# A change to a kernel

A Trainium2 kernel in raw Bass for eight cores. Each change is traced through the code before it is run; then its result is given, and at the end why.

## The inputs

From the reference program:

~~~python
D_MODEL = 1024
BATCH = 1
SEQ = 1024
DEPTH = 2
N_MIXERS = 4
HEAD_DIM = 64
N_HEADS = D_MODEL // HEAD_DIM
D_FF = 4 * D_MODEL
Q_BLOCK = 128
ROPE_THETA = 500000.0
ROT_DIM = HEAD_DIM // 4
RMS_EPS = 1e-6
NEG_INF = -1e30
FORCE_SCORE = 1e9
POOL_WINDOWS = (2, 4, 8, 16)
POOL_GROUP = D_MODEL // len(POOL_WINDOWS)
CONV_WIDTH = 3
NSA_KV_HEADS = 4
NSA_GROUP = N_HEADS // NSA_KV_HEADS
CMP_BLOCK = 32
CMP_STRIDE = 16
SLC_BLOCK = 64
SLC_TOPK = 16
WIN = 512
CMP_HIDDEN = 256
kernel_name = "hybrid_fox_pool_conv_nsa_trunk"
~~~

The reference program's inputs, by name, type and shape, before any split over the cores:

~~~text
x: float32 [1, 1024, 1024]
positions: int32 [1024]
l0_norm_mix: float32 [1024]
l0_fox_w_qkv: float32 [1024, 3072]
l0_fox_w_f: float32 [1024, 16]
l0_fox_b_f: float32 [16]
l0_fox_w_o: float32 [1024, 1024]
l0_norm_mlp: float32 [1024]
l0_mlp_w1: float32 [1024, 4096]
l0_mlp_w2: float32 [4096, 1024]
l1_norm_mix: float32 [1024]
l1_pool_w: float32 [4, 256, 256]
l1_pool_scale: float32 [1024]
l1_norm_mlp: float32 [1024]
l1_mlp_w1: float32 [1024, 4096]
l1_mlp_w2: float32 [4096, 1024]
l2_norm_mix: float32 [1024]
l2_conv_w_in: float32 [1024, 3072]
l2_conv_w: float32 [3, 1024]
l2_conv_w_out: float32 [1024, 1024]
l2_norm_mlp: float32 [1024]
l2_mlp_w1: float32 [1024, 4096]
l2_mlp_w2: float32 [4096, 1024]
l3_norm_mix: float32 [1024]
l3_nsa_w_in: float32 [1024, 2608]
l3_nsa_cmp_pe_k: float32 [32, 64]
l3_nsa_cmp_w1_k: float32 [2048, 256]
l3_nsa_cmp_w2_k: float32 [256, 64]
l3_nsa_cmp_pe_v: float32 [32, 64]
l3_nsa_cmp_w1_v: float32 [2048, 256]
l3_nsa_cmp_w2_v: float32 [256, 64]
l3_nsa_w_o: float32 [1024, 1024]
l3_norm_mlp: float32 [1024]
l3_mlp_w1: float32 [1024, 4096]
l3_mlp_w2: float32 [4096, 1024]
final_norm: float32 [1024]
~~~

## The kernel

This version passes the check below. Parts that the changes do not touch are left out, as marked.

~~~python
from contextlib import ExitStack
import numpy as np
import concourse.bass as bass
from concourse import mybir
F32 = mybir.dt.float32
F32R = mybir.dt.float32r
ACT = mybir.ActivationFunctionType
ALU = mybir.AluOpType
CORES = 8
T = 1024
D = 1024
P = 128
KD = D // P
HEADS = 16
HD = 64
PAIRS = HEADS // 2
FF = 4096
NF = FF // P
WINDOWS = (2, 4, 8, 16)
HALO = max(WINDOWS)
OWN = T // CORES
QN = OWN + HALO
Q2 = 2 * QN
# ... lines 24 to 31 stand in the diff
SCALE = HD ** -0.5
EPS = 1e-6
# ... lines 34 to 40 stand in the diff
STAT_AT = 14
O_EARLY = 2
O_AHEAD = 5
O_LAST = 4
GROUP = HALF // P
STACK = (slice(0, HALO), slice(32, 32 + HALO), slice(64, 64 + HALO))
# ... lines 47 to 55 left out
FIRST_LIMIT = 8
FIRST_AHEAD = 2
UP1_AHEAD = 15
TAIL_AHEAD = 8
def unit_order():
# ... lines 61 to 69 stand in the diff
        order += [("dn0", j, part) for part in range(NF // KD)]
        if j == POOL_AT:
            order.append(("pool", 0))
    order.append(("pool", 1))
    order += [("up1", c, kk) for kk in range(KPAIRS) for c in range(FIRST_GROUPS)]
    for c in range(FIRST_GROUPS, GROUPS):
        order += [("up1", c, kk) for kk in range(KPAIRS)]
        if c > FIRST_GROUPS:
            order += [("dn1", (c - FIRST_GROUPS - 1) * GROUP + i) for i in range(GROUP)]
    order += [("dn1", f) for f in range((GROUPS - FIRST_GROUPS - 1) * GROUP, NF)]
    return order
UNITS = unit_order()
U = {name: n for n, name in enumerate(UNITS)}
FIRST_B = U["o", 0]
UP1_ORDER = [name for name in UNITS if name[0] == "up1"]
def build(nc, weights, w_vg, x_t, x_own, b_f, gains, pool_scale, key_cols, mask, tri_in, ident_in, band_in, band_halo_in,
          gain_out, out):
    ctx = ExitStack()
    with ctx:
        def sem(name):
            return ctx.enter_context(nc.semaphore(name))
        base = (nc.sbuf_base + 31) // 32 * 32
        ctx.enter_context(nc.sbuf_tensor("arena", [P, ARENA // 4], F32))
        def at(name, shape, dt, off):
            return nc.alloc_sbuf_tensor_at(name, shape, dt, offset=base + off)
# ... lines 95 to 107 left out
        xr = at("residual", [P, KD * QN], F32, 7 * KB)
        sq_r = at("residual_squares", [P, KD * QN], F32, 7 * KB + 4608)
        GT = NT * HEADS
        tri, gate_z, gate_l, gate_a, gate_e = (at(n, [P, GT], F32, 7 * KB + 512 * i) for i, n in enumerate(
            ("lower_triangle", "gate_z", "gate_l", "gate_a", "gate_earlier")))
        keys_sb = at("key_cols", [P, 2 * NT], F32, 7 * KB + 2560)
        bf_sb = at("b_f", [P, HEADS], F32, 7 * KB + 2624)
# ... lines 115 to 121 stand in the diff
        RA = 112 * KB
        LP = 144 * KB
        x_stage = [at(f"x_stage{k}", [P, T], F32, LP + 4 * KB * k) for k in range(KD)]
        vg_raw = at("w_vg_raw", [P, KD * VG], F32, RA)
# ... lines 126 to 132 stand in the diff
        q_sb = [at(f"queries{i}", [P, QN], F32, HT + 576 * i) for i in range(2)]
        SC = HT + 4608
        sum_tmp = at("sum_tmp", [P, NT * Q2 // 2], F32, SC)
        max_all = at("max_all", [P, Q2], F32, SC + 4608)
        rstd_row = at("rstd_row", [P, QN], F32, SC + 5760)
# ... lines 138 to 141 left out
        idle_in = at("idle_operand", [P, HALF], F32, SC + 1024)
# ... lines 143 to 154 left out
        y_nat = at("y_nat", [P, D], F32, HT + 4 * KB)
        S2 = 198 * KB
# ... lines 157 to 159 left out
        z_stack = [at(f"pool_z_halo_parts{g}", [STACKED, 2 * P], F32R, off) for g, off in enumerate(
            (S2 + 1152, S2 + 3200, S2 + 6400, 1536))]
        y_sq = at("y_squares", [P, HALF], F32, S2)
        st_row = at("rstd_own_row", [P, QN], F32, S2 + 5760)
        st_ms = at("own_mean_square", [P, QN], F32, 1536)
# ... lines 165 to 180 stand in the diff
        ident_s, mask_s, gains_s, bf_s, tri_s = (sem(n) for n in ("ident_in", "mask_in", "gains_in", "bf_in", "tri_in"))
        keys_s, pscale_s, band_s, band_halo_s, xr_s, gout_s = (sem(n) for n in (
            "keys_in", "pscale_in", "band_in", "band_halo_in", "residual_in", "gain_row_in"))
# ... lines 184 to 189 stand in the diff
        consts_ready, e_zeroed, masked = sem("consts_ready"), sem("e_zeroed"), sem("masked")
        xg_hi, xg_lo, sq_done, sq_added = sem("xg_hi"), sem("xg_lo"), sem("sq_done"), sem("sq_added")
        stat_full, ms_done, rt_done, newton, rstd_done = (sem(n) for n in ("stat_full", "ms_done", "rt_done", "newton",
                                                                            "rstd_done"))
        diag_done, row_full, row_done = sem("diag_done"), sem("row_full"), sem("row_done")
        gate_step, gate_act = sem("gate_step"), sem("gate_act")
        col_full, ncol_done = sem("col_full"), sem("ncol_done")
        proj_full = sem("proj_full")
        v_done = sem("v_done")
        scale_done, k_done = sem("scale_done"), sem("k_done")
        q_half_done, q_step = sem("q_half_done"), sem("q_step")
        s_full, s_used, idle_ready = sem("s_full"), sem("s_used"), sem("idle_ready")
        max_step, max_done, sub_done, exp_done = sem("max_step"), sem("max_done"), sem("sub_done"), sem("exp_done")
        sum_step, sum_full, inv_done = sem("sum_step"), sem("sum_full"), sem("inv_done")
        pv_full, o_done, o_hi_done, o_lo_done = sem("pv_full"), sem("o_done"), sem("o_hi_done"), sem("o_lo_done")
        o_full, dn0_full, z_full = sem("o_full"), sem("dn0_full"), sem("z_full")
        x1_step, x2_step, x3_done = sem("x1_step"), sem("x2_step"), sem("x3_done")
        h_hi, h_lo, g_hi, g_lo, m_hi, m_lo = (sem(n) for n in ("h_hi", "h_lo", "g_hi", "g_lo", "m_hi", "m_lo"))
        sq1_step, sq2_done, sq2_added, sq3_done = (sem(n) for n in ("sq1_step", "sq2_done", "sq2_added", "sq3_done"))
        o_stat, dn0_stat, pool_stat = sem("o_stat"), sem("dn0_stat"), sem("pool_stat")
        inv1_step, inv3_step = sem("inv1_step"), sem("inv3_step")
        up_full, up_half, up_sum, up_relu, up_sq, hid_hi, hid_lo = (sem(n) for n in (
            "up_full", "up_half", "up_sum", "up_relu", "up_sq", "hid_hi", "hid_lo"))
        stacks_zeroed = sem("stacks_zeroed")
        z_hi_done, z_lo_done, z_twice_done, band_hi_done, band_lo_done, pooled = (sem(n) for n in (
            "z_hi_done", "z_lo_done", "z_twice_done", "band_hi_done", "band_lo_done", "pooled"))
        nat_full, nat_done = sem("nat_full"), sem("nat_done")
        relu1, sq1, turned, hid1_hi, hid1_lo = (sem(n) for n in ("relu1", "relu1_squared", "turned", "hid1_hi", "hid1_lo"))
        dn_full, y_sum, ss_done, fin_step, fin_rt = (sem(n) for n in ("dn_full", "y_sum", "ss_done", "fin_step", "fin_rt"))
        y_gain, y_done = sem("y_gain"), [sem(f"y_done{i}") for i in range(2)]
        y_out = [sem(f"y_out{i}") for i in range(2)]
        block = ctx.enter_context(nc.Block())
# ... lines 222 to 234 stand in the diff
                proj_banks.append(K1_BANK)
            elif name[0] == "v":
                proj_banks.append(LATER_V_BANKS[name[2]])
            else:
                proj_banks.append(9 - next(b for b in reversed(proj_banks) if b in (4, 5)))
        def proj_bank(n):
            return proj_banks[n]
        PV_BANKS, SUM_BANKS = [6] * (PAIRS - 1) + [4], [6] * (PAIRS - 1) + [5]
        def score_psum(t, half):
            return bank(t // 2 % 2 * 2 + half)[:, t % 2 * QN:(t % 2 + 1) * QN]
# ... lines 245 to 253 left out
        SS = VG + 16
        def xr_cols(j, first=0):
# ... lines 256 to 261 left out
        def used(u):
            name = UNITS[u]
            what = name[0]
            if what in "vkq":
                last = {"v": ("v", name[1], NT - 1), "k": ("k", name[1], 1), "q": name}[what]
                return proj_full, PROJ[last] + 1
            if what == "o":
                return o_full, name[1] + 1
            if what == "up0":
                return up_full, name[1] // 2 + 1
            if what == "dn0":
                parts = NF // KD - 1
                return (dn0_used, parts * name[1] + name[2] + 1) if name[2] < parts else (dn0_full, name[1] + 1)
            if what == "pool":
                return z_full, 2 * name[1] + 2
            if what == "up1":
                return up1_used, UP1_ORDER.index(name) + 1
            return dn1_used, name[1] + 1
        def split_limits():
# ... lines 281 to 291 left out
            limits["up1", FIRST_GROUPS - 1] = limits["first"] + FIRST_AHEAD
            for c in range(FIRST_GROUPS, GROUPS):
                limits["up1", c] = U["up1", c, KPAIRS - 1] + 1 + UP1_AHEAD
            limits["up1", GROUPS - 1] = U["dn1", (GROUPS - FIRST_GROUPS - 1) * GROUP] + TAIL_AHEAD
            for c in range(GROUPS - FIRST_GROUPS, GROUPS):
                limits["tail", c] = limits["up1", GROUPS - 1] + GROUP * (c - GROUPS + FIRST_GROUPS + 1)
            limits["tail", GROUPS - 1] = len(UNITS)
            return limits
        LIMIT = split_limits()
        @block.sync
# ... lines 302 to 321 stand in the diff
                        sp.wait_ge(proj_full, len(proj))
                    elif b < RING_B:
                        sp.wait_ge(pv_full, PAIRS)
                    else:
                        sp.wait_ge(*used(u - RING_B))
                    s = w_in_b[b % RING_B]
                sp.dma_start(slot_of(u)[0][:, :], weights[u]).then_inc(s, 16)
            for n, (k, c0, c1) in enumerate(X_PIECES):
                sp.dma_start(x_stage[k][:, c0:c1], x_t[k][:, c0:c1]).then_inc(x_in[n], 16)
                if k:
                    c = slice(k * VG, (k + 1) * VG)
                    sp.dma_start(vg_raw[:, c], w_vg[k]).then_inc(vg_in[k], 16)
            load_unit(0)
            sp.dma_start(ident[:, :], ident_in).then_inc(ident_s, 16)
            sp.dma_start(mask_sb[:, :], mask).then_inc(mask_s, 16)
            sp.dma_start(bf_sb[:, :], b_f.to_broadcast([P, HEADS])).then_inc(bf_s, 16)
            sp.dma_start(keys_sb[:, :], key_cols).then_inc(keys_s, 16)
            sp.dma_start(tri[:, :], tri_in).then_inc(tri_s, 16)
            sp.dma_start(pscale_sb[:, :], pool_scale).then_inc(pscale_s, 16)
            sp.dma_start(band[:, :], band_in).then_inc(band_s, 16)
            sp.dma_start(band_halo[:, :], band_halo_in).then_inc(band_halo_s, 16)
            for u in range(1, RING_A):
                load_unit(u)
            for u in range(RING_A, len(UNITS)):
                load_unit(u)
                if u == RING_A + 1:
                    sp.wait_ge(ncol_done, 1)
                    sp.dma_start(xr[:, :], x_own).then_inc(xr_s, 16)
                if u == U["up1", FIRST_GROUPS, 0]:
                    sp.wait_ge(dn0_full, KD)
                    sp.dma_start(gain_row[:, :], gain_out.to_broadcast([P, D])).then_inc(gout_s, 16)
            for i in range(2):
                sp.wait_ge(y_done[i], 1)
                sp.dma_start(out[:, i * HALF:(i + 1) * HALF], y_nat[:, i * HALF:(i + 1) * HALF]).then_inc(y_out[i], 16)
            for i in range(2):
                sp.wait_ge(y_out[i], 16)
        @block.gpsimd
        def _(gp):
            gp.memset(ones[:, :], 1.0).then_inc(consts_ready, 1)
            gp.memset(idle_in[:, :], 1.0).then_inc(idle_ready, 1)
            gp.memset(gate_e[:, 0:HEADS], 0.0).then_inc(e_zeroed, 1)
            for p in range(PAIRS):
                gp.wait_ge(max_step, 3 * p + 3)
                gp.partition_all_reduce(max_all[:, :], max_tmp[p % 2][:, 0:Q2], P, bass.bass_isa.ReduceOp.max).then_inc(max_done, 1)
# ... lines 366 to 380 left out
                else:
                    gp.wait_ge(sq2_added, j - 1)
                gp.wait_ge(sq2_done, j + 1)
                gp.tensor_tensor(sq_r[:, 0:QN], sq_r[:, 0:QN], sq_r[:, j * QN:(j + 1) * QN], ALU.add).then_inc(sq2_added, 1)
# ... lines 385 to 392 stand in the diff
        @block.scalar
        def _(act):
            split_at = [0]
            def split_until(n):
                for u in range(split_at[0], min(n, len(UNITS))):
                    raw, _, hi = slot_of(u)
                    split_wait(act, u)
                    act.activation(hi[:, :], raw[:, :], ACT.Copy).then_inc(w_hi, 1)
                    split_at[0] = u + 1
            def root(i, n, ms, rt):
                act.wait_ge(ms_done, i + 1)
                act.activation(rt[:, 0:n], ms[:, 0:n], ACT.Sqrt).then_inc(rt_done, 1)
            def v_part(q, t):
                n = PROJ["v", q, t]
# ... lines 407 to 415 stand in the diff
                act.wait_ge(proj_full, n + 1)
                act.activation(k_sb[:, c * HALF:(c + 1) * HALF], bank(proj_bank(n)), ACT.Copy).then_inc(k_done, 1)
            def q_halves(p):
                n = PROJ["q", p]
# ... lines 420 to 422 left out
                act.activation(q_half[:, :], ps[:, proj_bank(n) * HALF + QN:proj_bank(n) * HALF + Q2], ACT.Copy).then_inc(q_half_done, 1)
            act.dma_start(gain_sb[:, :], gains).then_inc(gains_s, 16)
            act.dma_start(vg_raw[:, 0:VG], w_vg[0]).then_inc(vg_in[0], 16)
# ... lines 426 to 428 left out
            for n, (k, c0, c1) in enumerate(X_PIECES):
                act.wait_ge(x_in[n], 16)
                act.activation(xg[:, k * T + c0:k * T + c1], x_stage[k][:, c0:c1], ACT.Copy, scale=gain_sb[:, k:k + 1]).then_inc(xg_hi, 1)
                if n == 0 or k:
                    c = slice(k * VG, (k + 1) * VG)
                    act.wait_ge(vg_in[k], 16)
                    act.activation(vg_hi[:, c], vg_raw[:, c], ACT.Copy).then_inc(vg_hi_done, 1)
# ... lines 436 to 446 left out
            act.activation(gate_l[:, :], gate_z[:, :], ACT.Abs).then_inc(gate_act, 1)
# ... lines 448 to 452 left out
            act.activation(rstd_row[:, :], bank(6)[:, 2 * P - QN:2 * P], ACT.Copy).then_inc(row_done, 1)
# ... lines 454 to 464 left out
            def attn_out(pair):
                act.wait_ge(o_done, pair + 1)
                act.activation(o_t[:, pair * Q2:pair * Q2 + QN], o_f32[:, :], ACT.Copy).then_inc(o_hi_done, 1)
            def probs(p, h):
                act.wait_ge(sub_done, 2 * p + h + 1)
                c = slice(h * NT * Q2 // 2, (h + 1) * NT * Q2 // 2)
                act.activation(logit[p % 2][:, c], logit[p % 2][:, c], ACT.Exp).then_inc(exp_done, 1)
# ... lines 472 to 496 left out
            k_part(2, 1)
            for p in range(2, PAIRS):
                act.wait_ge(pv_full, p - 1)
                for t in range(NT):
# ... lines 501 to 527 stand in the diff
                    attn_out(p)
            for j in range(KD):
                split_until(LIMIT["o", j])
                act.wait_ge(x1_step, 2 * j + 2)
                act.activation(h_t[:, j * Q2:j * Q2 + QN], xr[:, xr_cols(j)], ACT.Copy, scale=gain_sb[:, KD + j:KD + j + 1]).then_inc(h_hi, 1)
            def hid_part(i):
                act.wait_ge(up_sq, i + 1)
                act.activation(tokens3(hid, Q2, 2 * i, 2 * i + 2, 0, QN), act_sb[i % 3][:, :].rearrange("p (b n) -> p b n", n=QN),
                               ACT.Copy).then_inc(hid_hi, 1)
            act.activation(fin[:, 6:7], ones[:, 0:1], ACT.Sqrt).then_inc(consts_ready, 1)
            for i in range(NF // 2):
# ... lines 539 to 542 left out
                act.activation(half_sb[i % 2][:, :].rearrange("p (b n) -> p b n", n=QN), up_banks(i)[1], ACT.Copy).then_inc(up_half, 1)
# ... lines 544 to 552 left out
            def z_part(g):
# ... lines 554 to 556 left out
                act.activation(z_stack[g][STACK[0], :], halo, ACT.Copy).then_inc(z_hi_done, 1)
                act.activation(z_hi[:, g * 2 * P:(g + 1) * 2 * P], own, ACT.Copy).then_inc(z_hi_done, 1)
                act.wait_ge(z_hi_done, 2 * g + 1)
                act.activation(z_stack[g][STACK[2], :], z_stack[g][STACK[0], :].bitcast(F32), ACT.Copy).then_inc(z_twice_done, 1)
# ... lines 561 to 575 left out
            for c in BAND_HALVES:
                act.activation(band_hi[:, c], band[:, c], ACT.Copy, scale=pool_rstd[:, 0:1]).then_inc(band_hi_done, 1)
                if c.start == 0:
                    act.wait_ge(stacks_zeroed, len(WINDOWS) + 1)
                    for r in STACK[0:2]:
                        act.activation(band_stack[r, :], band_halo[:, :], ACT.Copy, scale=pool_rstd[0:HALO, 1:2]).then_inc(band_hi_done, 1)
# ... lines 582 to 616 left out
            for b in range(2):
                act.wait_ge(y_sum, b + 1)
                act.activation(y_sq[:, :], y_nat[:, b * HALF:(b + 1) * HALF], ACT.Square, accum_out=fin[:, b:b + 1]).then_inc(ss_done, 1)
# ... lines 620 to 625 left out
            act.activation(y_nat[:, 0:HALF], y_nat[:, 0:HALF], ACT.Copy, scale=fin[:, 6:7]).then_inc(y_done[0], 1)
        @block.vector
        def _(dve):
            split_at = [0]
            def split_until(n):
                for u in range(split_at[0], min(n, len(UNITS))):
                    raw, lo, hi = slot_of(u)
                    dve.wait_ge(w_hi, u + 1)
                    dve.tensor_tensor(lo[:, :], raw[:, :], hi[:, :].bitcast(F32), ALU.subtract).then_inc(w_lo, 1)
                    split_at[0] = u + 1
            def rstd(i, full, src, n, ms, rt, r0, nw, dst):
                dve.wait_ge(*full)
                dve.tensor_scalar(ms[:, 0:n], src, 1.0 / D, EPS, ALU.mult, ALU.add).then_inc(ms_done, 1)
# ... lines 639 to 647 left out
                dve.tensor_tensor(dst, r0[:, 0:n], nw[:, 0:n], ALU.mult).then_inc(rstd_done, 1)
            def q_scaled(p):
                dve.wait_ge(q_half_done, p + 1)
                dve.tensor_tensor(q_sb[p % 2][:, :], bank(proj_bank(PROJ["q", p]), QN), q_half[:, :], ALU.add).then_inc(q_step, 1)
                dve.wait_ge(q_step, 2 * p + 1)
                if p == 0:
                    dve.wait_ge(row_done, 1)
# ... lines 655 to 670 left out
            squares_sum(KD - 1)
            split_until(1)
            rstd(0, (stat_full, 1), bank(V0_ORDER[0])[:, SS:SS + NT], NT, *(tok_stat[:, i * NT:(i + 1) * NT] for i in range(4)),
                 rstd_col[:, :])
            g3 = lambda a: a[:, :].rearrange("p (t h) -> p t h", h=HEADS)
# ... lines 676 to 682 stand in the diff
            gate_rows(4, 8)
            dve.wait_ge(proj_full, NT)
            gate_rows(0, 4)
            dve.wait_ge(gate_step, 2)
            dve.wait_ge(bf_s, 16)
            dve.tensor_tensor(g3(gate_z), g3(gate_z), bf_sb[:, :].unsqueeze(1).broadcast_to([P, NT, HEADS]),
# ... lines 689 to 696 left out
            dve.scalar_tensor_tensor(g3(gate_a), g3(gate_z), 0.0, valid, ALU.min, ALU.mult).then_inc(gate_step, 1)
            dve.wait_ge(gate_act, 3)
            dve.tensor_tensor(g3(gate_l), g3(gate_l), valid, ALU.mult).then_inc(gate_step, 1)
# ... lines 700 to 704 left out
            for t in range(NT - 1):
                c = slice(t * HEADS, (t + 1) * HEADS)
                dve.wait_ge(gate_step, 6 + t)
                dve.tensor_tensor(gate_e[:, c.stop:c.stop + HEADS], gate_e[:, c], gate_a[:, c], ALU.add).then_inc(gate_step, 1)
            split_until(4)
            dve.wait_ge(col_full, 1)
            dve.tensor_tensor(g3(ncol), penalty, bank(COL_BANK, GT).rearrange("p (t h) -> p t h", h=HEADS), ALU.subtract).then_inc(ncol_done, 1)
# ... lines 712 to 714 left out
            def attn_out(p):
                dve.wait_ge(inv_done, p + 1)
                dve.wait_ge(pv_full, p + 1)
# ... lines 718 to 724 left out
            def maximum(p):
# ... lines 726 to 733 left out
                for step in range(3):
# ... lines 735 to 738 left out
                    dve.tensor_tensor(max_tmp[p % 2][:, 0:n], a[:, 0:n], a[:, n:2 * n], ALU.max).then_inc(max_step, 1)
# ... lines 740 to 770 left out
            for p in range(2, PAIRS):
                maximum(p)
                if p < PAIRS - 1:
                    attn_part(p - 2)
                    inverse_sums(p - 1)
# ... lines 776 to 786 stand in the diff
                    shifted(p, 0)
                    shifted(p, 1)
                    sums(p)
                    split_until(FIRST_B + 3)
# ... lines 791 to 793 left out
                    split_until(FIRST_B + 4)
# ... lines 795 to 797 left out
            for j in range(KD):
                x = xr[:, xr_cols(j)]
                dve.wait_ge(o_full, j + 1)
                for half in range(2):
                    if half:
                        dve.wait_ge(x1_step, 2 * j + 1)
                    dve.tensor_tensor(x, bank(O_BANKS[j])[:, half * QN:(half + 1) * QN], x, ALU.add).then_inc(x1_step, 1)
                split_until(LIMIT["o", j])
                dve.wait_ge(h_hi, j + 1)
                dve.scalar_tensor_tensor(h_t[:, j * Q2 + QN:(j + 1) * Q2], x, gain_sb[:, KD + j:KD + j + 1],
                                         h_t[:, j * Q2:j * Q2 + QN].bitcast(F32), ALU.mult, ALU.subtract).then_inc(h_lo, 1)
            def hid_part(i):
                dve.wait_ge(hid_hi, i + 1)
                dve.tensor_tensor(tokens3(hid, Q2, 2 * i, 2 * i + 2, QN, Q2), act_sb[i % 3][:, :].rearrange("p (b n) -> p b n", n=QN),
                                  tokens3(hid, Q2, 2 * i, 2 * i + 2, 0, QN).bitcast(F32), ALU.subtract).then_inc(hid_lo, 1)
            for i in range(NF // 2):
# ... lines 814 to 822 left out
                if i == STAT_AT // 2 + 2:
                    dve.wait_ge(o_stat, 1)
                    dve.tensor_scalar(st_ms[:, :], bank(O_STAT_BANK, QN), 1.0 / D, EPS, ALU.mult, ALU.add).then_inc(inv1_step, 1)
# ... lines 826 to 835 left out
            for j in range(KD):
# ... lines 837 to 841 left out
                for half in range(2):
                    dve.wait_ge(x2_step, 3 * j + 1 + half)
                    dve.tensor_tensor(x, both_sb[:, half * QN:(half + 1) * QN], x, ALU.add).then_inc(x2_step, 1)
# ... lines 845 to 886 left out
            dve.tensor_scalar(fin[:, 4:5], bank(POOL_STAT_BANK, 1), 1.0 / D, EPS, ALU.mult, ALU.add).then_inc(inv3_step, 1)
# ... lines 888 to 909 left out
            dve.tensor_scalar(ms, ms, 1.0 / D, EPS, ALU.mult, ALU.add).then_inc(fin_step, 1)
# ... lines 911 to 922 left out
        def _(pe):
            xg_hi_t = lambda k, c0, n: xg[:, k * T + c0:k * T + c0 + n]
            xg_lo_t = lambda k, c0, n: xg[:, (KD + k) * T + c0:(KD + k) * T + c0 + n]
            def bank_free(n):
                if proj_bank(n) < 4:
                    pe.wait_ge(s_used, 2 * NT * (V_PAIR[proj[n][1]] + 1) - 4 * (proj_bank(n) < 2))
                    return
                name = proj[max(m for m in range(n) if proj_bank(m) == proj_bank(n))]
                pe.wait_ge(*{"v": lambda: (v_done, NT * name[1] + (V0_ORDER.index(name[2]) if name[1] == 0 else name[2]) + 1),
                             "k": lambda: (k_done, 2 * name[1] + name[2] + 1),
# ... lines 933 to 949 stand in the diff
                for k in range(KD):
                    value_step(q, t, k)
            def key_step(p, c, k):
                n = PROJ["k", p, c]
                u = U["k", p]
                _, lo, hi = slot_of(u)
                if k == 0:
                    bank_free(n)
                    if c == 0:
                        pe.wait_ge(w_lo, u + 1)
# ... lines 960 to 962 left out
                mm = pe.matmul(bank(proj_bank(n)), lo[:, w], xg_hi_t(k, c * HALF, HALF), start=False, stop=(k == KD - 1))
                if k == KD - 1:
                    mm.then_inc(proj_full, 1)
# ... lines 966 to 968 left out
            def queries(p):
# ... lines 970 to 972 left out
                _, lo, hi = slot_of(u)
                pe.wait_ge(w_lo, u + 1)
                both = xg[:, :].rearrange("p (h k t) -> p h k t", h=2, k=KD)
                for k in range(KD):
# ... lines 977 to 981 left out
                    pe.matmul(bank(proj_bank(n), QN), lo[:, w], xg_hi_t(k, FIRST_Q, QN), start=False, stop=False)
                    if k:
                        mm = wide()
                mm.then_inc(proj_full, 1)
            def sums(p):
                pe.wait_ge(sum_step, 3 * p + 3)
# ... lines 988 to 994 stand in the diff
                mm.then_inc(sum_full, 1)
            def scores(p):
                pe.wait_ge(q_step, 2 * p + 2)
                if p == 0:
                    pe.wait_ge(ncol_done, 1)
                for c in range(2):
                    pe.wait_ge(k_done, 2 * p + c + 1)
                    for b in (2 * c, 2 * c + 1):
# ... lines 1003 to 1010 stand in the diff
                                mm = pe.matmul(score_psum(t, half), k_sb[r, t * P:(t + 1) * P], q_sb[p % 2][r, :], start=True, stop=True)
                        mm.then_inc(s_full, 1)
                    if p < PAIRS - 1:
                        for k in range(4 * c, 4 * c + 4):
# ... lines 1015 to 1034 stand in the diff
                wide = lambda: pe.matmul(dst[:, 0:Q2], hi[:, w], src[:, k * Q2:(k + 1) * Q2], start=first, stop=last)
                if first:
                    wide()
                mm = pe.matmul(dst[:, 0:QN], lo[:, w], src[:, k * Q2:k * Q2 + QN], start=False, stop=False)
                return mm if first else wide()
            def idle(b, n, src):
                for _ in range(n):
# ... lines 1042 to 1063 left out
            for k in range(1, KD):
# ... lines 1065 to 1067 left out
                for t in V0_ORDER:
                    pe.matmul(bank(t, VG), xg_hi_t(k, t * P, P), vg_hi[:, c], start=False, stop=False)
                    pe.matmul(bank(t, VG), xg_lo_t(k, t * P, P), vg_hi[:, c], start=False, stop=False)
                    mm = pe.matmul(bank(t, VG), xg_hi_t(k, t * P, P), vg_lo[:, c], start=False, stop=(k == KD - 1))
                    if k == KD - 1:
                        mm.then_inc(proj_full, 1)
                        if t == V0_ORDER[STAT_BEHIND]:
                            pe.wait_ge(sq_added, KD - 1)
                            for n in range(NT):
                                mm = pe.matmul(bank(V0_ORDER[0])[:, SS + n:SS + n + 1], sq_sum[:, n * P:(n + 1) * P], ones[:, 0:1],
                                               start=True, stop=True)
                            mm.then_inc(stat_full, 1)
            keys(0, 0)
            pe.wait_ge(diag_done, 1)
            pe.wait_ge(v_done, V0_ORDER.index(6) + 1)
# ... lines 1083 to 1085 left out
            pe.wait_ge(v_done, NT)
# ... lines 1087 to 1090 left out
            for p in range(PAIRS):
                scores(p)
                if p < PAIRS - 1:
                    if p:
                        sums(p - 1)
                    queries(p + 1)
# ... lines 1097 to 1109 stand in the diff
            pe.wait_ge(s_used, 2 * NT * PAIRS)
            def attn_product(j, k):
                u = U["o", j]
                _, lo, hi = slot_of(u)
                if k == 0:
                    pe.wait_ge(w_lo, u + 1)
                if j == 0 or k == PAIRS - 1:
                    pe.wait_ge(o_lo_done, k + 1)
                mm = token_step(bank(O_BANKS[j]), slice(k * P, (k + 1) * P), lo, hi, o_t, k, k == 0, k == PAIRS - 1)
                if k == PAIRS - 1:
                    mm.then_inc(o_full, 1)
# ... lines 1121 to 1128 left out
            def up(f, k):
                i, half = divmod(f, 2)
                u = U["up0", f]
                _, lo, hi = slot_of(u)
                if k == 0:
                    pe.wait_ge(w_lo, u + 1)
# ... lines 1135 to 1138 left out
                mm = token_step(bank(2 * (i % 3) + half), slice(k * P, (k + 1) * P), lo, hi, h_t, k, k == 0, k == KD - 1)
                if half and k == KD - 1:
                    mm.then_inc(up_full, 1)
# ... lines 1142 to 1150 left out
            def pool_product(g):
                u = U["pool", g // 2]
                _, lo, hi = slot_of(u)
                pe.wait_ge(w_lo, u + 1)
                pe.wait_ge(g_lo, 2 * g + 2)
                pe.wait_ge(up_sum, NF // 2)
                for out_z, first, last in zip(z_psum(g), (HALO, 0), (QN, HALO)):
                    for kt in range(2):
# ... lines 1159 to 1163 left out
                        mm = pe.matmul(out_z, x_hi, lo[:, c], start=False, stop=(kt == 1))
                mm.then_inc(z_full, 1)
# ... lines 1166 to 1182 left out
            for j in range(KD):
                if j >= 2:
                    pe.wait_ge(x2_step, 3 * (j - 2) + 1)
                for part in range(NF // KD):
                    u = U["dn0", j, part]
                    _, lo, hi = slot_of(u)
                    pe.wait_ge(w_lo, u + 1)
                    for kk in range(KD):
# ... lines 1191 to 1193 left out
                        mm = token_step(bank(DN0_BANKS[j % 2]), slice(kk * P, (kk + 1) * P), lo, hi, hid, k, k == 0, k == NF - 1)
# ... lines 1195 to 1198 left out
            def stat(first, last, start):
                for i, c in enumerate((HALO, 0)):
                    mm = pe.matmul(bank(DN0_STAT_BANKS[i], 1), sq_r[:, first + c:first + c + P], ones[:, 0:1], start=start, stop=last)
# ... lines 1202 to 1210 left out
            def up_group(c, k):
                u = U["up1", c, k // 2]
                _, lo, hi = slot_of(u)
# ... lines 1214 to 1221 left out
                mm = pe.matmul(bank(c % 4), x_hi, lo[:, w], start=False, stop=(k == KD - 1))
                if k % 2:
                    mm.then_inc(up1_used, 1)
            def turn(c):
# ... lines 1226 to 1232 left out
                for i in range(GROUP):
                    mm = pe.transpose(bank(4 + c % 2)[:, i * P:(i + 1) * P], hid_nat[c % 3][:, i * P:(i + 1) * P], ident[:, :])
                mm.then_inc(turned, 1)
            def down(c):
                last = c == GROUPS - 1
                for n, (i, b) in enumerate([(i, b) for b in range(2) for i in range(GROUP)] if last else
# ... lines 1239 to 1241 left out
                    _, lo, hi = slot_of(u)
# ... lines 1243 to 1250 left out
                    mm = pe.matmul(bank(6 + b), h_hi_t, lo[:, cols], start=False, stop=(f == NF - 1))
                    if f == NF - 1:
                        mm.then_inc(dn_full, 1)
                    elif b and not last:
                        mm.then_inc(dn1_used, 1)
# ... lines 1256 to 1271 left out
            for j in range(KD):
                mm = pe.transpose(bank(4 + j // 4)[:, j % 4 * P:(j % 4 + 1) * P], xr[:, xr_cols(j, HALO)], ident[:, :])
                if j % 4 == 3:
                    mm.then_inc(nat_full, 1)
            for c in range(FIRST_GROUPS, GROUPS):
                for k in range(KD):
                    up_group(c, k)
                if c == FIRST_GROUPS:
                    pe.wait_ge(nat_done, 2)
                    pe.wait_ge(sq3_done, KD)
                    for k in range(KD):
                        mm = pe.matmul(bank(POOL_STAT_BANK, 1), sq_r[:, k * OWN:(k + 1) * OWN], ones[:, 0:1], start=(k == 0),
                                       stop=(k == KD - 1))
                    mm.then_inc(pool_stat, 1)
# ... lines 1286 to 1292 left out
def host_constants(core):
    first = (CORES - 1 - core) * OWN
# ... lines 1295 to 1299 left out
    token = np.arange(OWN) + core * OWN
    s, t = np.arange(-HALO, OWN)[:, None], np.arange(OWN)[None, :]
    band = np.stack([np.where((s <= t) & (s > t - w), 1.0 / np.minimum(token + 1, w), 0) - (s == t) for w in WINDOWS], 1)
    band = (band * there[FIRST_Q:, None, None]).astype(np.float32)
    return {"mask": np.ascontiguousarray(mask, np.float32), "key_cols": key_cols,
            "band": np.ascontiguousarray(band[HALO:].reshape(OWN, -1)),
            "band_halo": np.ascontiguousarray(band[:HALO, :, :HALO].reshape(HALO, -1)),
            "tri": np.triu(np.ones((P, P), np.float32)), "ident": np.eye(P, dtype=np.float32)}
def weight_units(w_qkv, w_o, w1_0, w2_0, w_pool, w1_1, w2_1):
# ... lines 1309 to 1315 stand in the diff
        "up0": lambda f: tiles(w1_0, f * P, P),
        "dn0": lambda j, part: tiles(w2_0[part * D:(part + 1) * D], j * P, P),
        "pool": lambda i: tiles(w_pool[2 * i:2 * i + 2].reshape(4 * P, 2 * P), 0, 2 * P),
        "up1": lambda c, kk: tiles(w1_1[kk * 2 * P:(kk + 1) * 2 * P], c * HALF, HALF),
        "dn1": lambda f: w2_1[f * P:(f + 1) * P],
    }
    return np.stack([cut[name[0]](*name[1:]) for name in UNITS])
def kernel(**inputs):
    import concourse.bacc as _bacc
    from concourse.bass_utils import run_bass_kernel_spmd as _run
    v = {name: np.asarray(a) for name, a in inputs.items()}
    columns = lambda a: np.ascontiguousarray(a.reshape(-1, P).T)
# ... lines 1328 to 1334 stand in the diff
        "pool_scale": columns(v["l1_pool_scale"]),
        "gain_out": np.ascontiguousarray(v["final_norm"].reshape(1, D)),
    }
    cores = []
    for core in range(CORES):
        n = (core + 1) * OWN
        x = np.zeros((T, D), np.float32)
# ... lines 1342 to 1356 left out
~~~

## The check

Each version is built for the chip and then run in the instruction-level simulator with its race detector on. The run must end, and the outputs must be finite and agree with the reference within bounds. A version can fail by a data race, a semaphore race, a deadlock, NaN or inf, wrong values, a read of memory that it has not written, or a refusal by the build. The simulator fills memory that was never written with NaN and refuses most reads of bytes that still belong to an earlier tile.

## Change 1, to the kernel above

~~~diff
--- before.py
+++ after.py
@@ -24,8 +24,10 @@
 FIRST_Q = T - QN
 NT = T // P
 HALF = 512
-VQ = 256
-VG = VQ + HEADS
+V_WIDTHS = (384, 384, 256)
+V_FIRST = (0, 3, 6)
+V_BEHIND = 2
+VG = V_WIDTHS[0] + HEADS
 V0_ORDER = (4, 5, 6, 7, 0, 1, 2, 3)
 X_PIECES = [(0, HALF, HALF + 2 * P), (0, HALF + 2 * P, T), (0, 0, HALF)] + [(k, 0, T) for k in range(1, KD)]
 FIRST_PIECES = len(X_PIECES) - KD + 1
@@ -34,7 +36,7 @@
 NEG = -1e30
 KB = 1024
 ARENA = 206 * KB
-RING_A, RING_B = 4, 16
+RING_A, RING_B = 5, 16
 SQ_BUFS = 3
 STAT_BEHIND = 0
 SPLIT_AHEAD = 14
@@ -61,9 +63,9 @@
     order = [("k", 0), ("q", 0)]
     for p in range(PAIRS - 1):
         order += [("q", p + 1), ("k", p + 1)]
-        if p in (2, 4):
-            order += [("v", p // 2, 0), ("v", p // 2, 1)]
-    order += [("v", 3, 0), ("v", 3, 1)]
+        if p == V_BEHIND:
+            order += [("v", 1, i) for i in range(3)]
+    order += [("v", 2, 0), ("v", 2, 1)]
     order += [("o", j) for j in range(KD)]
     order += [("up0", f) for f in range(NF)]
     for j in range(KD):
@@ -115,7 +117,7 @@
         XG = 16 * KB
         xg = at("x_gain_parts", [P, 2 * KD * T], F32R, XG)
         VK = 80 * KB
-        v_sb = at("values", [P, NT * VQ], F32, VK)
+        v_sb = [at(f"values{g}", [P, NT * n], F32, VK + off) for g, (n, off) in enumerate(zip(V_WIDTHS, (0, 20 * KB, 0)))]
         k_sb = at("keys", [P, T], F32, VK + 16 * KB)
         sq_x = [at(f"x_squares{i}", [P, T], F32, VK + 16 * KB + 4 * KB * i) for i in range(SQ_BUFS)]
         sq_sum = at("x_squares_sum", [P, T], F32, VK + 28 * KB)
@@ -126,7 +128,7 @@
         vg_lo = at("w_vg_lo", [P, KD * VG], F32R, RA)
         vg_hi = at("w_vg_hi", [P, KD * VG], F32R, RA + 4 * KD * VG)
         logit = [at(f"logit{i}", [P, NT * Q2], F32, LP + 9216 * i) for i in range(2)]
-        max_tmp = [at(f"max_tmp{i}", [P, NT * Q2 // 2], F32, LP + 18432 + 9216 * i) for i in range(2)]
+        max_tmp = [at(f"max_tmp{i}", [P, NT * Q2 // 2], F32, LP + 18432 + 4608 * i) for i in range(2)]
         OT = 180 * KB
         o_t = at("attn_out_parts", [P, PAIRS * Q2], F32R, OT)
         HT = 189 * KB
@@ -165,16 +167,22 @@
         def ring_slot(n, off):
             return (at(f"w_raw{n}", [P, 1024], F32, off), at(f"w_lo{n}", [P, 1024], F32R, off),
                     at(f"w_hi{n}", [P, 1024], F32R, off + 4 * KB))
-        ring_a = [ring_slot(f"a{i}", RA + 8 * KB * i) for i in range(RING_A)]
-        a_places = [RA + 8 * KB * ((FIRST_B + i + RING_A - 1) % RING_A) for i in range(RING_A)]
+        A_PLACES = [RA + 8 * KB * i for i in range(4)] + [LP + 27648]
+        parts_a = at("w_parts_a", [P, 4 * 2048], F32R, RA)
+        ring_a = [(at(f"w_rawa{i}", [P, 1024], F32, off), parts_a[:, 2048 * i:2048 * i + 1024],
+                   parts_a[:, 2048 * i + 1024:2048 * (i + 1)]) for i, off in enumerate(A_PLACES[0:4])] + [ring_slot("a4", A_PLACES[4])]
+        def place_a(u):
+            return (u + 2) % RING_A
+        a_left = [u for u in range(FIRST_B - RING_A, FIRST_B) if place_a(u) < 4]
+        a_places = [A_PLACES[place_a(u)] for u in a_left]
         b_places = a_places[0:2] + [VK + 24 * KB, VK + 16 * KB] + a_places[2:4] + [XG + 8 * KB * i for i in range(8)]
         b_places += [VK, VK + 8 * KB]
         ring_b = [ring_slot(f"b{i}", off) for i, off in enumerate(b_places)]
-        slot_q0 = ring_slot("q0", LP + 18432)
+        slot_first = [ring_slot("k0", OT), ring_slot("q0", LP + 18432)]
         def slot_of(u):
-            if u == 1:
-                return slot_q0
-            return ring_a[(u + RING_A - 1) % RING_A] if u < FIRST_B else ring_b[(u - FIRST_B) % RING_B]
+            if u < 2:
+                return slot_first[u]
+            return ring_a[place_a(u)] if u < FIRST_B else ring_b[(u - FIRST_B) % RING_B]
         ps = ctx.enter_context(nc.psum_tensor("acc", [P, 8 * HALF], F32))
         def bank(b, n=HALF):
             return ps[:, b * HALF:b * HALF + n]
@@ -184,6 +192,7 @@
         x_in = [sem(f"x_in{i}") for i in range(len(X_PIECES))]
         vg_in = [sem(f"w_vg_in{i}") for i in range(KD)]
         vg_hi_done, vg_lo_done = sem("w_vg_hi"), sem("w_vg_lo")
+        w_in_first = [sem(f"w_in_first{i}") for i in range(2)]
         w_in_a = [sem(f"w_in_a{i}") for i in range(RING_A)]
         w_in_b = [sem(f"w_in_b{i}") for i in range(RING_B)]
         w_hi, w_lo, dn0_used, up1_used, dn1_used = (sem(n) for n in ("w_hi", "w_lo", "dn0_used", "up1_used", "dn1_used"))
@@ -222,13 +231,13 @@
         proj = [("v", 0, t) for t in V0_ORDER] + [("k", 0, 0), ("q", 0), ("k", 0, 1)]
         for p in range(PAIRS - 1):
             proj += [("k", p + 1, 0), ("q", p + 1), ("k", p + 1, 1)]
-            if p in (2, 4):
-                proj += [("v", p // 2, t) for t in range(NT)]
-        proj += [("v", 3, t) for t in range(NT)]
+            if p == V_BEHIND:
+                proj += [("v", 1, t) for t in range(NT)]
+        proj += [("v", 2, t) for t in range(NT)]
         PROJ = {name: n for n, name in enumerate(proj)}
         K1_BANK, COL_BANK = 7, 3
         LATER_V_BANKS = (4, 5, 0, 1, 2, 3, 4, 5)
-        V_PAIR = {1: 2, 2: 4, 3: PAIRS - 1}
+        V_PAIR = {1: V_BEHIND, 2: PAIRS - 1}
         proj_banks = list(V0_ORDER)
         for name in proj[NT:]:
             if name[0] == "k" and name[2]:
@@ -302,20 +311,20 @@
         def _(sp):
             def load_unit(u):
                 if u < FIRST_B:
-                    if u >= RING_A:
+                    if u >= RING_A + 2:
                         sp.wait_ge(*used(u - RING_A))
                     elif u == 1:
                         sp.wait_ge(sq_done, KD - 1)
                         sp.wait_ge(xg_lo, FIRST_PIECES + KD - 2)
                     elif u:
                         sp.wait_ge(proj_full, NT)
-                    s = w_in_a[(u + RING_A - 1) % RING_A]
+                    s = w_in_first[u] if u < 2 else w_in_a[place_a(u)]
                 else:
                     b = u - FIRST_B
                     if b < 2:
-                        sp.wait_ge(*used(u - RING_A))
+                        sp.wait_ge(*used(a_left[b]))
                     elif b == 2:
-                        sp.wait_ge(row_done, 1)
+                        sp.wait_ge(pv_full, V_FIRST[2])
                     elif b == 3:
                         sp.wait_ge(s_full, NT // 2 * PAIRS)
                     elif b < RING_B - 2:
@@ -385,8 +394,10 @@
             gp.wait_ge(dn0_full, KD)
             gp.memset(band_stack[:, :].bitcast(F32), 0.0).then_inc(stacks_zeroed, 1)
         def split_wait(eng, u):
-            if u < FIRST_B:
-                eng.wait_ge(w_in_a[(u + RING_A - 1) % RING_A], 16 * (u // RING_A + 1))
+            if u < 2:
+                eng.wait_ge(w_in_first[u], 16)
+            elif u < FIRST_B:
+                eng.wait_ge(w_in_a[place_a(u)], 16 * len(range(2, u + 1)[::-RING_A]))
             else:
                 b = u - FIRST_B
                 eng.wait_ge(w_in_b[b % RING_B], 16 * (b // RING_B + 1))
@@ -407,9 +418,10 @@
                 act.wait_ge(proj_full, n + 1)
                 if q == 0:
                     act.wait_ge(gate_step, 1 if t >= 4 else 2)
-                elif t == 0:
-                    act.wait_ge(pv_full, 2 * q)
-                act.activation(v_sb[:, t * VQ:(t + 1) * VQ], bank(proj_bank(n), VQ), ACT.Copy,
+                elif q == 2 and t == 0:
+                    act.wait_ge(pv_full, V_FIRST[1])
+                w = V_WIDTHS[q]
+                act.activation(v_sb[q][:, t * w:(t + 1) * w], bank(proj_bank(n), w), ACT.Copy,
                                scale=rstd_col[:, t:t + 1]).then_inc(v_done, 1)
             def k_part(p, c):
                 n = PROJ["k", p, c]
@@ -501,27 +513,27 @@
                     logits(p, t)
                 if p < PAIRS - 1:
                     attn_out(p - 2)
-                    split_until(U["k", p + 1] + 3)
+                    split_until(U["k", p + 1] + (4 if p == V_BEHIND else 3))
                     k_part(p + 1, 0)
                     q_halves(p + 1)
                     probs(p, 0)
                     probs(p, 1)
                     k_part(p + 1, 1)
-                    if p in (2, 4):
+                    if p == V_BEHIND:
                         for t in range(NT):
-                            v_part(p // 2, t)
+                            v_part(1, t)
                             if t == 3:
-                                split_until(U["v", p // 2, 1] + 3)
+                                split_until(U["v", 1, 2] + 3)
                 else:
                     attn_out(p - 2)
                     for t in range(3):
-                        v_part(3, t)
+                        v_part(2, t)
                     probs(p, 0)
                     probs(p, 1)
                     for t in range(3, 5):
-                        v_part(3, t)
+                        v_part(2, t)
                     for t in range(5, NT):
-                        v_part(3, t)
+                        v_part(2, t)
                     split_until(FIRST_B + 3)
                     attn_out(p - 1)
                     split_until(FIRST_B + 5)
@@ -676,7 +688,7 @@
             per_tile = lambda a: a.unsqueeze(2).broadcast_to([P, NT, HEADS])
             valid, penalty = per_tile(keys_sb[:, 0:NT]), per_tile(keys_sb[:, NT:2 * NT])
             def gate_rows(t0, t1):
-                dve.tensor_tensor(g3(gate_z)[:, t0:t1], ps[:, :].rearrange("p (t n) -> p t n", n=HALF)[:, t0:t1, VQ:VG],
+                dve.tensor_tensor(g3(gate_z)[:, t0:t1], ps[:, :].rearrange("p (t n) -> p t n", n=HALF)[:, t0:t1, V_WIDTHS[0]:VG],
                                   rstd_col[:, t0:t1].unsqueeze(2).broadcast_to([P, t1 - t0, HEADS]), ALU.mult).then_inc(gate_step, 1)
             dve.wait_ge(rstd_done, 1)
             dve.wait_ge(proj_full, 4)
@@ -776,11 +788,11 @@
                     q_scaled(p + 1)
                     shifted(p, 0)
                     shifted(p, 1)
-                    split_until(U["k", p + 1] + 3)
+                    split_until(U["k", p + 1] + (4 if p == V_BEHIND else 3))
                     sums(p)
                     attn_out(p - 1)
-                    if p in (2, 4):
-                        split_until(U["v", p // 2, 1] + 3)
+                    if p == V_BEHIND:
+                        split_until(U["v", 1, 2] + 3)
                 else:
                     attn_part(p - 2)
                     inverse_sums(p - 1)
@@ -933,17 +945,24 @@
                              "q": lambda: (q_step, 2 * name[1] + 1)}[name[0]]())
             def value_step(q, t, k):
                 n = PROJ["v", q, t]
-                dst = bank(proj_bank(n), VQ)
-                u = U["v", q, k // 4]
-                _, lo, hi = slot_of(u)
-                c = slice(k % 4 * VQ, (k % 4 + 1) * VQ)
+                dst = bank(proj_bank(n), V_WIDTHS[q])
                 if k == 0:
                     bank_free(n)
-                if t == 0 and k % 4 == 0:
-                    pe.wait_ge(w_lo, u + 1)
-                pe.matmul(dst, xg_hi_t(k, t * P, P), hi[:, c], start=(k == 0), stop=False)
-                pe.matmul(dst, xg_lo_t(k, t * P, P), hi[:, c], start=False, stop=False)
-                mm = pe.matmul(dst, xg_hi_t(k, t * P, P), lo[:, c], start=False, stop=(k == KD - 1))
+                if q == 1:
+                    dst = dst.rearrange("p (s n) -> p s n", s=3)
+                    slots = parts_a[:, 0:3 * 2048].rearrange("p (s n) -> p s n", s=3)
+                    lo, hi = slots[:, :, k * P:(k + 1) * P], slots[:, :, 1024 + k * P:1024 + (k + 1) * P]
+                    if t == 0 and k == 0:
+                        pe.wait_ge(w_lo, U["v", 1, 2] + 1)
+                else:
+                    u = U["v", 2, k // 4]
+                    c = slice(k % 4 * V_WIDTHS[2], (k % 4 + 1) * V_WIDTHS[2])
+                    lo, hi = (w[:, c] for w in slot_of(u)[1:])
+                    if t == 0 and k % 4 == 0:
+                        pe.wait_ge(w_lo, u + 1)
+                pe.matmul(dst, xg_hi_t(k, t * P, P), hi, start=(k == 0), stop=False)
+                pe.matmul(dst, xg_lo_t(k, t * P, P), hi, start=False, stop=False)
+                mm = pe.matmul(dst, xg_hi_t(k, t * P, P), lo, start=False, stop=(k == KD - 1))
                 if k == KD - 1:
                     mm.then_inc(proj_full, 1)
             def values(q, t):
@@ -988,7 +1007,7 @@
                 if SUM_BANKS[p] in PV_BANKS[:p]:
                     pe.wait_ge(o_done, p)
                 if p == PAIRS - 1:
-                    pe.wait_ge(v_done, NT * (PAIRS // 2))
+                    pe.wait_ge(v_done, NT * len(V_WIDTHS))
                 for half in range(2):
                     mm = pe.matmul(sum_psum(p)[half * HD:(half + 1) * HD, :], ones[:, 0:HD], sum_tmp[:, half * QN:(half + 1) * QN],
                                    start=True, stop=True)
@@ -1003,8 +1022,8 @@
                         done = NT // 2 * p + b
                         if done >= 2:
                             pe.wait_ge(s_used, 4 * (done - 1))
-                        if p in (3, 5) and b < 2:
-                            pe.wait_ge(v_done, NT * (p // 2) + LATER_V_BANKS.index(2 * b + 1) + 1)
+                        if p == V_BEHIND + 1 and b < 2:
+                            pe.wait_ge(v_done, NT + LATER_V_BANKS.index(2 * b + 1) + 1)
                         for t in (2 * b, 2 * b + 1):
                             for half in range(2):
                                 r = slice(half * HD, (half + 1) * HD)
@@ -1015,20 +1034,21 @@
                             key_step(p + 1, 0, k)
                     else:
                         for k in range(KD):
-                            value_step(3, c, k)
+                            value_step(2, c, k)
             def weighted_values(p):
                 if PV_BANKS[p] in PV_BANKS[:p]:
                     pe.wait_ge(o_done, p)
                 if PV_BANKS[p] == SUM_BANKS[p]:
                     pe.wait_ge(inv_done, p + 1)
                 out_v = bank(PV_BANKS[p], QN)
+                g = max(i for i, first in enumerate(V_FIRST) if first <= p)
                 for t in range(NT):
-                    pe.wait_ge(v_done, NT * (p // 2) + t + 1 if p > 1 else NT)
+                    pe.wait_ge(v_done, NT * g + t + 1 if g else NT)
                     if t % 4 == 0:
                         pe.wait_ge(exp_done, 2 * p + t // 4 + 1)
                     for half in range(2):
-                        c, q = t * VQ + p % 2 * P + half * HD, t * Q2 + half * QN
-                        mm = pe.matmul(out_v[half * HD:(half + 1) * HD, :], v_sb[:, c:c + HD], logit[p % 2][:, q:q + QN],
+                        c, q = t * V_WIDTHS[g] + (p - V_FIRST[g]) * P + half * HD, t * Q2 + half * QN
+                        mm = pe.matmul(out_v[half * HD:(half + 1) * HD, :], v_sb[g][:, c:c + HD], logit[p % 2][:, q:q + QN],
                                        start=(t == 0), stop=(t == NT - 1))
                 mm.then_inc(pv_full, 1)
             def token_step(dst, w, lo, hi, src, k, first, last):
@@ -1097,13 +1117,13 @@
                     keys(p + 1, 1)
                     if p:
                         weighted_values(p - 1)
-                    if p in (2, 4):
+                    if p == V_BEHIND:
                         for t in range(NT):
-                            values(p // 2, t)
+                            values(1, t)
                 else:
                     sums(p - 1)
                     for t in range(2, NT):
-                        values(3, t)
+                        values(2, t)
                     weighted_values(p - 1)
                     sums(p)
                     weighted_values(p)
@@ -1309,7 +1329,8 @@
     def tiles(w, c0, n):
         return w.reshape(-1, P, w.shape[1])[:, :, c0:c0 + n].transpose(1, 0, 2).reshape(P, -1)
     cut = {
-        "v": lambda q, half: tiles(w_qkv[half * HALF:(half + 1) * HALF], 2 * D + q * VQ, VQ),
+        "v": lambda g, i: (tiles(w_qkv, 2 * D + V_FIRST[1] * P + i * P, P) if g == 1 else
+                           tiles(w_qkv[i * HALF:(i + 1) * HALF], 2 * D + V_FIRST[2] * P, V_WIDTHS[2])),
         "k": lambda p: tiles(w_qkv, D + p * P, P),
         "q": lambda p: tiles(w_qkv, p * P, P),
         "o": lambda j: tiles(w_o, j * P, P),
@@ -1328,7 +1349,7 @@
     shared = {
         "weights": weight_units(v["l0_fox_w_qkv"], v["l0_fox_w_o"], v["l0_mlp_w1"], v["l0_mlp_w2"], v["l1_pool_w"],
                                 v["l1_mlp_w1"], v["l1_mlp_w2"]),
-        "w_vg": np.ascontiguousarray(np.concatenate([v["l0_fox_w_qkv"][:, 2 * D:2 * D + VQ], v["l0_fox_w_f"]], 1)
+        "w_vg": np.ascontiguousarray(np.concatenate([v["l0_fox_w_qkv"][:, 2 * D:2 * D + V_WIDTHS[0]], v["l0_fox_w_f"]], 1)
                                      .reshape(KD, P, VG)),
         "b_f": np.ascontiguousarray(v["l0_fox_b_f"].reshape(1, HEADS)),
         "gains": np.concatenate([columns(v[n]) for n in ("l0_norm_mix", "l0_norm_mlp", "l1_norm_mix", "l1_norm_mlp")], 1),
~~~

### Trace

1. The hunks, in order.
 - Constants: value groups of 384, 384 and 256 columns starting at pairs 0, 3, 6; `VG` goes from 272 to 400. `RING_A` goes from 4 to 5.
 - `unit_order` and `proj`: v group 1 after p = 2, group 2 last.
 - Memory: three `v_sb` tensors; `max_tmp` stride 4608; ring A in `parts_a` plus a fifth place at `LP + 27648`; unit 0 at `OT`; `a_left` and `a_places`.
 - Semaphores: `w_in_first` added; `w_in_a` is one longer.
 - SP: waits in `load_unit`. `split_wait`: new counts.
 - ACT and DVE: `v_part`, split limits, gate columns.
 - PE: `value_step` with a three-slot operand, `sums`, `scores`, `weighted_values`.
 - Host: slices of `w_qkv`.

2. Unit numbers: k0=0, q0=1, q1=2, k1=3, q2=4, k2=5, q3=6, k3=7, v1=8,9,10, q4=11, k4=12, q5=13, k5=14, q6=15, k6=16, q7=17, k7=18, v2=19,20, `FIRST_B`=21. `place_a(u) = (u+2)%5` gives 2→4, 3→0, 4→1, 5→2, 6→3, 7→4, then 8,9,10→0,1,2. The v1 units fill places 0 to 2, as `parts_a[:, 0:3 * 2048]` needs. Units 19 and 20 take places 1 and 2.

3. Load counts: `len(range(2, u + 1)[::-RING_A])` starts at u and steps down by 5. It gives 1 for u=2, 2 for u=7, 3 for u=12, 1 for u=3 and 4 for u=18. These equal the loads made into each place. Units 0 and 1 have their own semaphores, each reaching 16.

4. Slot reuse. For u ≥ 7 the wait is `used(u - 5)`, the previous occupant: 7 waits for q1, 8 for k1, 10 for k2. Units 13, 14, 15 wait for `used(8..10)`, each of which is the projection ("v",1,7), so no load overwrites a v1 slot while any tile still reads all three. Units 11 and 12 use places 3 and 4, outside the operand.

5. Space for `w_vg`: 8·400·4 = 12800 bytes per copy; hi ends at RA+25600. That crosses RA+24576, the old home of unit 0, which is now at `OT`. Units 3 to 6 wait for `proj_full` ≥ 8 before entering RA. `OT` to OT+8192 lies inside `o_t` (9216 bytes), first written by `attn_out(0)`, which follows pv of pair 0 and hence the k0 products. Among printed buffers nothing else is there early: `x_stage` ends at 176 KB.

6. Does unit 2 overwrite live input? Place 4 is LP+27648 to LP+35840, over part of `x_stage6` and all of `x_stage7`. The guard is `proj_full` ≥ NT. PE passes `pe.wait_ge(sq_added, KD - 1)` after the first tile of the last k, so count 8 implies that the last squares were added. It also implies the k=7 low parts, which the xg_lo matmuls multiply; their explicit wait is in left-out lines. The upper end, 179 KB, is below `OT` at 180 KB.

7. `max_tmp`: each is 1152·4 = 4608 bytes, so the two end at LP+27648, exactly where place 4 begins. The q0 slot, LP+18432 to LP+26624, now also overlaps `max_tmp[1]`. That buffer is first written for pair 1, after pair 1 scores and so after PE completed q0. This order holds because MATMULs complete in program order, as the Trainium skill's TensorE page states.

8. Values memory: group 0 is VK to VK+12 KB, `k_sb` is VK+16 to +20 KB, group 1 is VK+20 to +32 KB, group 2 is VK to +8 KB. Group 1 covers `sq_x` buffers and `sq_sum`, whose reads end before `proj_full` = 8. Group 2 overwrites group 0, behind `act.wait_ge(pv_full, V_FIRST[1])`, that is 3: pairs 0, 1, 2 are done. Group 0 now reaches VK+8 to +12 KB; the printed tensors put only a late B slot there, guarded by `pv_full` = 8.

9. B places: `a_left` = [16,18,19,20] at places 3,0,1,2. Slot 0 waits for k6 and slot 1 for k7, the right occupants. Slots 4 and 5 wait for all of `proj`. Slot 2 (VK+24 KB) waits for `pv_full` ≥ 6, ending group 1. Slot 3 (VK+16 to +24 KB) overlaps both keys and group 1; its own wait is only `s_full` = 32, but SP has already passed `pv_full` ≥ 6 in order.

10. Can that stronger wait form a cycle? `weighted_values(5)` runs at PE p=6 and needs nothing from units 21 upward. ACT and DVE first split unit 23 at p=7. No cycle arises.

11. Split at p=2: `U["k",3] + 4` = 11, so units 8 to 10. Their loads need k1, q2, k2, all projected by p=1. PE waits `w_lo` ≥ 11. At t == 3, the limit 13 needs units 11 and 12, whose loads wait for q3 and k3; PE issues those before `values(1, t)`. At p=3 the limit is 15, needing v1 finished. The v1 tiles 6 and 7 need banks 4 and 5 freed by `v_part(1, 0..1)`, which ACT performs in p=2. At p=6 the limit 21 reaches unit 20, behind q6, projected in p=5. Each closes.

12. `value_step` for q=1: destination 3·128 = 384 fp32, inside one bank. The moving operand for slot s is `1024 + k*P` for hi and `k*P` for lo, matching `parts_a` halves. Host `tiles(w_qkv, 2D + 384 + i*128, 128)` is k-major, 128 columns each. Output columns are s·128, so pair 3+s matches `(p - V_FIRST[g]) * P`. Partition is dim 0, and the slot step is an element step inside the row. For group 2, start 768 and width 256 match. Slots hold APs instead of handles; each use slices or bitcasts them.

13. PSUM: banks 0 and 1 for v1 wait `s_used` ≥ 48−4 = 44, and banks 2 and 3 wait 48, the counts after pair 2. `scores(3)` waits `v_done` ≥ 8+3+1 = 12 for banks 0 and 1, and 14 for banks 2 and 3. The wait at p=5 rightly disappears, since no values precede it. `sums(7)` waits 24, exactly 3·8. `weighted_values` waits 8g+t+1: 9 for p=3, 17 for p=6.

14. Gates: columns 384 to 400 of each bank; statistics at `SS` = 416 to 424, below 512. `xr` now loads after unit 6, still behind `ncol_done`, which needs only units 0 to 3 split.

15. Weighing: no fault was found in printed lines. The riskiest new access is the three-slot read of units 8 to 10, closed by `w_lo` ≥ 11 before it and `used(u - RING_A)` after it. Left-out allocations near VK+8 KB and `OT` are the remaining doubt. The forecast is a pass.

Verdict before the run: it passes the check (chance of passing: 84 in 100).

### Result

The version passed the check. It also gave the right result on a Trainium2 chip.

## Why change 1 passed

A near version read memory that it had not written, or went out of bounds:

~~~text
RuntimeError: Attempt to read data for sbuf tensor w_three_152 (id: 110) accessed memory that's potentially conflicting with
  - w_hia0_139 (line 96, 
~~~

From that version to this one:

~~~diff
--- before.py
+++ after.py
@@ -169,6 +169,7 @@
                     at(f"w_hi{n}", [P, 1024], F32R, off + 4 * KB))
         A_PLACES = [RA + 8 * KB * i for i in range(4)] + [LP + 27648]
-        ring_a = [ring_slot(f"a{i}", off) for i, off in enumerate(A_PLACES)]
-        wide_a = at("w_three", [P, 3 * 2048], F32R, RA)
+        parts_a = at("w_parts_a", [P, 4 * 2048], F32R, RA)
+        ring_a = [(at(f"w_rawa{i}", [P, 1024], F32, off), parts_a[:, 2048 * i:2048 * i + 1024],
+                   parts_a[:, 2048 * i + 1024:2048 * (i + 1)]) for i, off in enumerate(A_PLACES[0:4])] + [ring_slot("a4", A_PLACES[4])]
         def place_a(u):
             return (u + 2) % RING_A
@@ -950,5 +951,5 @@
                 if q == 1:
                     dst = dst.rearrange("p (s n) -> p s n", s=3)
-                    slots = wide_a[:, :].rearrange("p (s n) -> p s n", s=3)
+                    slots = parts_a[:, 0:3 * 2048].rearrange("p (s n) -> p s n", s=3)
                     lo, hi = slots[:, :, k * P:(k + 1) * P], slots[:, :, 1024 + k * P:1024 + (k + 1) * P]
                     if t == 0 and k == 0:
~~~

The place most likely to break was the group 1 value product, where one moving operand spans three ring slots. Its hi part is `slots[:, :, 1024 + k * P:1024 + (k + 1) * P]`, so for k = 0 and slot 0 it starts 4096 bytes into ring A. ACT writes those bytes through `slot_of(u)`. In this version both sides go through one tensor: `ring_a` holds the slices of `parts_a`, and the product reads `parts_a[:, 0:3 * 2048]`.

In the near version the split wrote `w_hia0` and the product read a second tensor, `w_three`, laid over the same bytes. Its message names exactly that pair: a read through `w_three_152` of memory that `w_hia0_139` holds. The rule is the checker's: it refuses most reads of bytes still held under another tensor's name, this matmul operand's among them, even when address and data are right. The message shows it.

The data themselves are ready and stay in place. PE waits for `w_lo` at `U["v", 1, 2] + 1` = 11, and the loads of units 13, 14 and 15 into places 0, 1 and 2 wait for `used(8)` to `used(10)`, each the last group 1 product. The near version's addresses are the same, so its fault is likely the checker's alone; it was not run on the chip.

The trace in hindsight. The forecast was right. Step 12 decides it with steps 2, 4 and 11: units 8 to 10 sit in places 0 to 2, are split by `w_lo` 11, and are read in matching halves of `parts_a`. Step 12 matched offsets but did not say that writer and reader must share one tensor name, the point on which the near version fell.

Step 6 rests partly on left-out lines for the low parts' wait. Steps 8 and 5 left open unseen tensors near VK+8 KB and `OT`; the passing run shows no conflict there under the checker, and the chip's right result agrees.

To carry over. When a change lets one operand span several buffers placed by hand at fixed offsets, check that the writes and the wide read go through the same tensor, as well as that bytes, halves and waits agree.
